# A change to a kernel

A Trainium2 kernel in Tile. Each change is traced through the code before it is run; then its result is given, and at the end why.

## The inputs

From the reference program:

~~~python
D_MODEL = 1024
BATCH = 1
SEQ = 256
DEPTH = 2
D_FF = 2816
CHUNK = 128
A_GROUPS = 8
A_GROUP_DIM = 128
A_WIDTH = A_GROUPS * A_GROUP_DIM
B_HEAD_DIM = 64
B_WIDTH = D_MODEL
B_HEADS = B_WIDTH // B_HEAD_DIM
DECAY_LORA = 64
AAA_LORA = 64
MV_LORA = 32
GATE_WIDTH = 2 * D_MODEL
SHIFT_WIDTH_FIRST = 3 * B_WIDTH + DECAY_LORA + AAA_LORA
SHIFT_WIDTH_REST = SHIFT_WIDTH_FIRST + MV_LORA
IN_WIDTH_FIRST = GATE_WIDTH + 2 * A_WIDTH + SHIFT_WIDTH_FIRST
IN_WIDTH_REST = GATE_WIDTH + 2 * A_WIDTH + SHIFT_WIDTH_REST
NORM_EPS = 1e-6
LN_EPS = 1e-5
GN_EPS = 64e-5
kernel_name = "hybrid_gmlp_rwkv7_macaron"
_first_inputs = setup_inputs
_narrow_inputs = setup_inputs
~~~

The reference program's inputs, by name, type and shape:

~~~text
x: float32 [1, 256, 1024]
w_in_first: float32 [1024, 7296]
mu_first: float32 [3200]
w_in_rest: float32 [1, 1024, 7328]
mu_rest: float32 [1, 3232]
rwkv_v0: float32 [1, 1024]
rwkv_v2: float32 [1, 32, 1024]
ffn1_norm: float32 [2, 1024]
ffn1_w_gu: float32 [2, 1024, 5632]
ffn1_w_down: float32 [2, 2816, 1024]
mix_norm: float32 [2, 1024]
sgu_ln_g: float32 [2, 1024]
sgu_ln_b: float32 [2, 1024]
sgu_w_s: float32 [2, 8, 128, 128]
sgu_b_s: float32 [2, 8, 128]
rwkv_w0: float32 [2, 1024]
rwkv_w2: float32 [2, 64, 1024]
rwkv_a0: float32 [2, 1024]
rwkv_a2: float32 [2, 64, 1024]
rwkv_k_k: float32 [2, 1024]
rwkv_k_a: float32 [2, 1024]
rwkv_r_k: float32 [2, 16, 64]
rwkv_gn_g: float32 [2, 1024]
rwkv_gn_b: float32 [2, 1024]
w_proj_a: float32 [2, 1024, 1024]
w_proj_b: float32 [2, 1024, 1024]
w_out: float32 [2, 1024, 1024]
ffn2_norm: float32 [2, 1024]
ffn2_w_gu: float32 [2, 1024, 5632]
ffn2_w_down: float32 [2, 2816, 1024]
final_norm: float32 [1024]
~~~

## The kernel

This version passes the check below. Parts that the changes do not touch are left out, as marked.

~~~python
import math
from contextlib import ExitStack
import concourse.bass as bass
import concourse.tile as tile
from concourse import mybir
from concourse.masks import make_identity
from concourse._compat import with_exitstack
F32 = mybir.dt.float32
F32R = mybir.dt.float32r
AF = mybir.ActivationFunctionType
ALU = mybir.AluOpType
AX = mybir.AxisListType
PSUM = bass.MemoryType.PSUM
P = 128
D = 1024
NK = D // P
NTB = 2
KAPPA = math.exp(-0.5)
NORM_EPS = 1e-6
LN_EPS = 1e-5
GN_EPS = 64e-5
RAW_BUFS = 3
HL_BUFS = 4
Z_BUFS = 10
W_BUFS = 19
LD_BUFS = 2
T_BUFS = 8
V_MU, V_MUT, V_MUV, V_A0, V_KK, V_KA, V_RK, V_GG, V_GB, V_BS, V_V0, V_N = (
    0, 24, 25, 26, 34, 42, 50, 58, 66, 74, 82, 90)
class Trunk:
    def __init__(self, ctx, tc, a, out):
# ... lines 32 to 34 left out
        pool = lambda name, bufs, **k: ctx.enter_context(tc.tile_pool(name=name, bufs=bufs, **k))
# ... lines 36 to 44 left out
    def nm(self, s):
        self.uid += 1
        return f"{s}_{self.uid}"
    def zt(self, shape, dt=F32):
        return self.zp.tile(shape, dt, tag="z", name=self.nm("z"))
    def wt(self, shape, dt=F32):
        return self.zp.tile(shape, dt, tag="w", name=self.nm("w"), bufs=W_BUFS)
    def ld(self, shape):
        return self.zp.tile(shape, F32, tag="ld", name=self.nm("ld"), bufs=LD_BUFS)
    def tt(self, shape, dt=F32):
        return self.tp.tile(shape, dt, tag="t", name=self.nm("t"))
    def st(self, shape, tag, bufs=None):
        return self.sp.tile(shape, F32, tag=tag, name=self.nm(tag), bufs=bufs)
    def gp(self):
        return self.gps.tile([P, 512], F32, tag="g", name=self.nm("g"))
    def mp(self):
        return self.mps.tile([P, 512], F32, tag="m", name=self.nm("m"))
    def ht(self, alloc=None):
        alloc = alloc or self.zt
        return [[alloc([P, 4, NTB * P], F32R) for _ in range(2)] for _ in range(2)]
    def first_consts(self):
        nc, cp = self.nc, self.cp
        self.ident = cp.tile([P, P], F32, name="ident")
        make_identity(nc, self.ident)
        self.mhalf = cp.tile([P, 1], F32, name="mhalf")
        nc.gpsimd.memset(self.mhalf, -0.5)
    def consts(self):
        nc, cp = self.nc, self.cp
        self.blk1 = cp.tile([P, P], F32, name="blk1")
# ... lines 74 to 79 left out
        self.tri2 = cp.tile([P, P], F32, name="tri2")
        nc.gpsimd.affine_select(out=self.tri2, in_=self.blk1, compare_op=ALU.is_ge, fill=0.0, base=0,
                                pattern=[[1, P]], channel_multiplier=-1)
        self.mask = cp.tile([P, P], F32, name="mask")
# ... lines 84 to 89 left out
        self.cent = cp.tile([P, P], F32, name="cent")
        nc.vector.scalar_tensor_tensor(self.cent, self.blk1, -1.0 / 64, self.ident, ALU.mult, ALU.add)
        self.vec, self.omm, self.omka, self.hka = [], [], [], []
    def layer_vectors(self, l):
        nc, a = self.nc, self.a
        rows = self.zt([P, P])
# ... lines 96 to 108 left out
        ps = self.mp()
        nc.tensor.transpose(ps[:, :P], rows, self.ident)
        vec = self.cp.tile([P, V_N], F32, name=f"vec{l}")
        nc.vector.tensor_copy(vec, ps[:, :V_N])
        omm = self.cp.tile([P, 26], F32, name=f"omm{l}")
        nc.vector.tensor_scalar(omm, vec[:, 0:26], -1.0, 1.0, ALU.mult, ALU.add)
        omka = self.cp.tile([P, 8], F32, name=f"omka{l}")
        nc.vector.tensor_scalar(omka, vec[:, V_KA:V_KA + 8], -0.5, 1.0, ALU.mult, ALU.add)
        hka = self.cp.tile([P, 8], F32, name=f"hka{l}")
# ... lines 118 to 124 left out
    def col_units(self, w, c0, n=512, nk=2):
        v = w[:, c0:c0 + n].rearrange("(k p) c -> p k c", p=P)
        return [(v[:, k:k + nk, :], nk, n) for k in range(0, w.shape[0] // P, nk)]
    def plan(self):
# ... lines 129 to 139 left out
        for l in range(self.depth):
            w_in = a["w_in_first"] if l == 0 else a["w_in_rest"][l - 1]
            def ffn(n):
                for c in self.gu_order:
                    u.extend(self.col_units(a[f"{n}_w_gu"][l], 512 * c))
                u.extend(self.col_units(a[f"{n}_w_down"][l], 0, 1024, 1))
            ffn("ffn1")
            G, U, V, R = 0, 2048, 3072, 4096
# ... lines 148 to 170 left out
    def pump(self):
        nc = self.nc
        with self.tc.high_priority(offset=2000):
            while self.n_load < min(len(self.units), self.n_used + RAW_BUFS + HL_BUFS - 1):
                ap, nk, n = self.units[self.n_load]
                t = self.wp.tile([P, nk, n], F32, tag="wr", name=self.nm("wr"), bufs=RAW_BUFS)
# ... lines 177 to 183 left out
    def emit_split(self):
        nc = self.nc
        ap, nk, n = self.units[self.n_split]
        raw = self.raw.pop(self.n_split)
        hi = self.wp.tile([P, nk, n], F32R, tag="wh", name=self.nm("wh"))
        lo = self.wp.tile([P, nk, n], F32R, tag="wl", name=self.nm("wl"))
        nc.scalar.copy(hi, raw)
        nc.vector.tensor_tensor(lo, raw, hi.bitcast(F32), ALU.subtract)
        self.split[self.n_split] = (hi, lo)
        self.n_split += 1
    def take(self):
        while self.n_split <= self.n_used:
            self.pump()
        r = self.split.pop(self.n_used)
        self.n_used += 1
        self.pump()
        return r
    def mm3(self, ps, xh, xl, wh, wl, first, last):
        mm = self.nc.tensor.matmul
        mm(ps, lhsT=xh, rhs=wh, start=first, stop=False)
        mm(ps, lhsT=xh, rhs=wl, start=False, stop=False)
        mm(ps, lhsT=xl, rhs=wh, start=False, stop=last)
    def chunk_a(self, x, token_first):
        xh, xl = x
        ps = [self.gp() for _ in range(NTB)]
        def go(tb, u, k0):
            hi, lo = u
            for k in range(2):
                kt = k0 + k
                ts = slice(tb * P, tb * P + P)
                self.mm3(ps[tb], xh[kt // 4][:, kt % 4, ts], xl[kt // 4][:, kt % 4, ts], hi[:, k, :], lo[:, k, :],
                         kt == 0, kt == NK - 1)
        if token_first:
            us = []
            for i in range(4):
                us.append(self.take())
                go(0, us[i], 2 * i)
            for i in range(4):
                go(1, us[i], 2 * i)
        else:
            for i in range(4):
                u = self.take()
                for tb in range(NTB):
                    go(tb, u, 2 * i)
        return ps
    def chunk_b(self, x):
        xh, xl = x
        ps = [self.gp().rearrange("p (i t) -> p i t", i=2) for _ in range(2)]
        mm = self.nc.tensor.matmul
# ... lines 233 to 245 left out
    def block_b(self, x):
        xh, xl = x
        ps = self.gp()[:, 0:256]
        hi, lo = self.take()
        mm = self.nc.tensor.matmul
        for kt in range(NK):
            mm(ps, lhsT=hi[:, kt, :], rhs=xh[kt // 4][:, kt % 4, :], start=kt == 0, stop=False)
            mm(ps, lhsT=hi[:, kt, :], rhs=xl[kt // 4][:, kt % 4, :], start=False, stop=False)
            mm(ps, lhsT=lo[:, kt, :], rhs=xh[kt // 4][:, kt % 4, :], start=False, stop=kt == NK - 1)
        return ps
    def transpose_split(self, src, xh, xl, tb):
        nc = self.nc
        n = src.shape[1] // P
        ps = self.mp()
        for i in range(n):
            nc.tensor.transpose(ps[:, i * P:(i + 1) * P], src[:, i * P:(i + 1) * P], self.ident)
        pv = ps.rearrange("p (k t) -> p k t", t=P)[:, :n, :]
        hi = xh[:, :n, tb * P:tb * P + P]
        lo = xl[:, :n, tb * P:tb * P + P]
        nc.scalar.copy(hi, pv)
        nc.vector.tensor_tensor(lo, pv, hi.bitcast(F32), ALU.subtract)
    def bcast(self, vec, alloc=None, queue=None):
        t = (alloc or self.ld)([P, D])
        (queue or self.nc.gpsimd).dma_start(t, vec.partition_broadcast(P))
        return t
    def norm_begin(self):
        self.ss = [self.st([P, 2], "ss") for _ in range(NTB)]
        self.h = [None] * NTB
    def norm_half(self, tb, j, g):
        nc = self.nc
        if j == 0:
            self.h[tb] = self.zt([P, D])
        js = slice(512 * j, 512 * j + 512)
        x = self.x[tb][:, js]
        nc.scalar.activation(self.tt([P, 512]), x, AF.Square, scale=1.0 / 32, accum_out=self.ss[tb][:, j:j + 1])
        nc.vector.tensor_tensor(self.h[tb][:, js], x, g[:, js], ALU.mult)
    def norm_scale(self, tb):
        nc, h = self.nc, self.h[tb]
        r = self.st([P, 1], "rs")
        nc.vector.tensor_scalar(r, self.ss[tb][:, 0:1], self.ss[tb][:, 1:2], NORM_EPS, ALU.add, ALU.add)
        nc.gpsimd.tensor_tensor(r, r, self.mhalf, ALU.pow)
        nc.vector.tensor_scalar(h[:, 0:512], h[:, 0:512], r, None, ALU.mult)
        nc.scalar.mul(h[:, 512:1024], h[:, 512:1024], r)
        return h
    def norm_finish(self, tb, xt):
        h = self.norm_scale(tb)
        for j in range(2):
            self.transpose_split(h[:, 512 * j:512 * j + 512], xt[0][j], xt[1][j], tb)
    def ffn(self, l, n, ht, before, after, aside=None):
        nc, dff = self.nc, self.dff
        nkd = dff // P
        gates = {}
        aT = []
        def put_act(t, k0, k1):
            aT.append((k0, k1, t))
        for ci, c in enumerate(self.gu_order):
            ps = self.chunk_a(ht, ci == 0)
            if ci == 2 and aside:
                aside()
            c0, c1 = 512 * c, 512 * c + 512
# ... lines 306 to 332 left out
        ps = [[self.gp() for _ in range(2)] for _ in range(NTB)]
        def go(tb, u, kt):
            hi, lo = u
            ts = slice(tb * P, tb * P + P)
            xh, xl = act[kt]
            for j in range(2):
                js = slice(512 * j, 512 * j + 512)
                self.mm3(ps[tb][j], xh[:, ts], xl[:, ts], hi[:, 0, js], lo[:, 0, js], kt == 0, kt == nkd - 1)
        tail = min(HL_BUFS, nkd)
# ... lines 342 to 353 left out
    def residual(self, tb, ps, scale, after):
        nc = self.nc
        if tb == 0:
            self.norm_begin()
        for j in range(2):
            s = self.x[tb][:, 512 * j:512 * j + 512]
            nc.vector.scalar_tensor_tensor(s, ps[j], scale, s, ALU.mult, ALU.add)
            self.norm_half(tb, j, self.g)
        self.save_x(tb)
        after(tb)
    def load_x(self, queues):
        self.x = [self.wt([P, D]) for _ in range(NTB)]
        for tb in range(NTB):
            queues[tb].dma_start(self.x[tb], self.xsrc[tb])
    def save_x(self, tb):
        if tb == 0:
            self.n_x += 1
        if self.n_x < 3 * self.depth:
            self.xsrc[tb] = self.xspill[self.n_x % 2][tb]
            self.nc.gpsimd.dma_start(self.xsrc[tb], self.x[tb])
    def sgu_weights(self, l):
# ... lines 375 to 380 left out
        for h in range(2):
            ps = self.mp()
            for i in range(4):
                nc.tensor.transpose(ps[:, i * P:(i + 1) * P], ws[:, 4 * h + i, :], self.ident)
            nc.scalar.copy(wsT[:, 4 * h:4 * h + 4, :].rearrange("p g t -> p (g t)"), ps)
        return wsT
    def sgu_v_half(self, st, j, ps):
        nc = self.nc
        if j == 0:
            st["v"], st["u"] = [], []
            st["s"] = [self.st([P, 2, 6], "bsv") for _ in range(NTB)]
        st["v"].append(self.zt([P, NTB, 512]))
        for tb in range(NTB):
            v = st["v"][j][:, tb, :]
            nc.scalar.activation(v, ps[tb], AF.Gelu_apprx_tanh)
            nc.vector.bn_stats(st["s"][tb][:, j, :], v)
    def sgu_v_norm(self, l, st):
# ... lines 398 to 400 left out
        for tb in range(NTB):
            mv = self.st([P, 2], "mv")
            nc.vector.bn_aggr(mv, st["s"][tb].rearrange("p a b -> p (a b)"))
            r = self.st([P, 1], "rs")
            nc.vector.tensor_scalar(r, mv[:, 1:2], LN_EPS, None, ALU.add)
            nc.gpsimd.tensor_tensor(r, r, self.mhalf, ALU.pow)
            for j in range(2):
                v = st["v"][j][:, tb, :]
                js = slice(512 * j, 512 * j + 512)
                nc.vector.tensor_scalar(v, v, mv[:, 0:1], r, ALU.subtract, ALU.mult)
                nc.vector.tensor_tensor(v, v, g[:, js], ALU.mult)
                nc.gpsimd.tensor_tensor(v, v, b[:, js], ALU.add)
    def sgu_u_half(self, st, ps):
        nc = self.nc
        u = self.zt([P, NTB, 512])
        st["u"].append(u)
        for tb in range(NTB):
            nc.scalar.activation(u[:, tb, :], ps[tb], AF.Gelu_apprx_tanh)
    def sgu_mix(self, l, st):
        nc = self.nc
        wsT = st["wsT"]
        yT = [[], []]
        bs = self.vec[l][:, V_BS:V_BS + 8]
        for j in range(2):
            for p in range(2):
                yT[p].append(self.zt([P, 4, NTB * P], F32R))
            for tb in range(NTB):
                ps = self.mp()
                for i in range(4):
                    nc.tensor.matmul(ps[:, i * P:(i + 1) * P], lhsT=wsT[:, 4 * j + i, :],
                                     rhs=st["v"][j][:, tb, i * P:(i + 1) * P], start=True, stop=True)
                for i in range(4):
                    g = 4 * j + i
                    u = st["u"][j][:, tb, i * P:(i + 1) * P]
                    nc.vector.scalar_tensor_tensor(u, ps[:, i * P:(i + 1) * P], bs[:, g:g + 1], u, ALU.add, ALU.mult)
                self.transpose_split(st["u"][j][:, tb, :], yT[0][j], yT[1][j], tb)
        return yT
    def shift(self, l, o, ps, col, rows=slice(0, P)):
        nc = self.nc
        nc.scalar.mul(o, ps, self.omm[l][rows, col:col + 1])
        nc.vector.scalar_tensor_tensor(o[:, 1:256], ps[:, 0:255], self.vec[l][rows, col:col + 1], o[:, 1:256],
                                       ALU.mult, ALU.add)
    def rwkv_tail(self, l, ht, st):
        nc = self.nc
        ps = self.block_b(ht)
# ... lines 446 to 451 left out
        if l:
            ps = self.block_b(ht)
            self.shift(l, wd[96:128, :], ps[96:128, :], V_MUV, slice(96, 128))
        st["ec"] = self.st([P, 8, 4], "ec", 1)
    def rwkv_cols(self, l, ht, j, g):
        ps = self.chunk_b(ht)
        o = (self.zt if g else self.wt)([P, 4, 256])
        for i in range(4):
            self.shift(l, o[:, i, :], ps[i // 2][:, i % 2, :], V_MU + 8 * j + 4 * g + i)
        return o
    def rwkv_rates(self, l, g, st, gr):
        nc, a = self.nc, self.a
        V = self.vec[l]
        mm = nc.tensor.matmul
        k_, v_ = gr["k"], gr["v"]
        TTm = nc.vector.tensor_tensor
        gs = slice(512 * g, 512 * g + 512)
        lw = self.ld([P, 2, 512])
        nc.gpsimd.dma_start(lw[0:64, 0, :], a["rwkv_w2"][l][:, gs])
        nc.gpsimd.dma_start(lw[64:65, 0, :], a["rwkv_w0"][l].rearrange("(o d) -> o d", o=1)[:, gs])
        nc.gpsimd.dma_start(lw[64:128, 1, :], a["rwkv_a2"][l][:, gs])
        if l:
            nc.gpsimd.dma_start(lw[96:128, 0, :], a["rwkv_v2"][l - 1][:, gs])
        pn = self.mp().rearrange("p (b h) -> p b h", h=8)[:, 0:NTB, :]
        for q in range(2):
            sq = self.tt([P, 2, 256])
            for i in range(2):
                c = V_KK + 4 * g + 2 * q + i
                nc.scalar.activation(sq[:, i, :], k_[:, 2 * q + i, :], AF.Square, scale=V[:, c:c + 1])
                for tb in range(NTB):
                    h = 4 * q + 2 * i
                    mm(pn[:, tb, h:h + 2], lhsT=sq[:, i, tb * P:tb * P + P], rhs=self.blk1[:, 0:P:64],
                       start=True, stop=True)
        rn = self.st([P, NTB, 8], "rn", 2)
        nc.vector.tensor_scalar(rn, pn, 1e-24, None, ALU.max)
        nc.gpsimd.tensor_tensor(rn, rn, self.mhalf.rearrange("p (a b) -> p a b", b=1).broadcast_to([P, NTB, 8]),
                                ALU.pow)
        gr["rn"] = rn
        sg = self.wt([P, NTB, 512])
        for tb in range(NTB):
            ps = self.mp()
            mm(ps, lhsT=st["wd"][0:65, tb * P:tb * P + P], rhs=lw[0:65, 0, :], start=True, stop=True)
            nc.scalar.activation(sg[:, tb, :], ps, AF.Tanh, scale=0.5)
            nc.vector.tensor_scalar(sg[:, tb, :], sg[:, tb, :], 0.5, 0.5, ALU.mult, ALU.add)
        gr["sg"] = sg
        gr["at"] = []
        for q in range(2):
            hp0 = 4 * g + 2 * q
            ps = self.mp().rearrange("p (i t) -> p i t", i=2)
            at = self.tt([P, 2, 256])
            for i in range(2):
                hs = slice((2 * q + i) * P, (2 * q + i) * P + P)
                mm(ps[:, i, :], lhsT=lw[64:128, 1, hs], rhs=st["ad"][64:128, :], start=True, stop=True)
                nc.scalar.activation(at[:, i, :], ps[:, i, :], AF.Tanh, scale=0.5,
                                     bias=V[:, V_A0 + hp0 + i:V_A0 + hp0 + i + 1])
            gr["at"].append(at)
        for q in range(2 if l else 0):
            hp0 = 4 * g + 2 * q
            v2 = v_[:, 2 * q:2 * q + 2, :]
            ps = self.mp().rearrange("p (i t) -> p i t", i=2)
            vm = self.tt([P, 2, 256])
            for i in range(2):
                hs = slice((2 * q + i) * P, (2 * q + i) * P + P)
                mm(ps[:, i, :], lhsT=lw[96:128, 0, hs], rhs=st["wd"][96:128, :], start=True, stop=True,
                   tile_position=(96, 0))
                nc.scalar.activation(vm[:, i, :], ps[:, i, :], AF.Tanh, scale=0.5,
                                     bias=V[:, V_V0 + hp0 + i:V_V0 + hp0 + i + 1])
            d = self.tt([P, 2, 256])
            nc.gpsimd.dma_start(d, self.vspill[g][:, 2 * q:2 * q + 2, :])
            TTm(d, d, v2, ALU.subtract)
            nc.vector.scalar_tensor_tensor(d, vm, 1.0, d, ALU.add, ALU.mult)
            nc.vector.scalar_tensor_tensor(v2, d, 0.5, v2, ALU.mult, ALU.add)
        if l == 0 and self.depth > 1:
            nc.gpsimd.dma_start(self.vspill[g], v_)
    def rwkv_pairs(self, l, g, st, gr):
        nc = self.nc
        V = self.vec[l]
        mm = nc.tensor.matmul
        TTm = nc.vector.tensor_tensor
        c8 = lambda t: t.rearrange("p i (c s) -> p (i c) s", s=64)
        jb, jk = g, 1 - g
        for q in range(2):
            hp0 = 4 * g + 2 * q
            k2, r2 = (gr[n][:, 2 * q:2 * q + 2, :] for n in ("k", "r"))
            at, rn = gr["at"][q], gr["rn"]
            ps = self.mp().rearrange("p (i t) -> p i t", i=2)
            for i in range(2):
                hs = slice((2 * q + i) * P, (2 * q + i) * P + P)
                for tb in range(NTB):
                    mm(ps[:, i, tb * P:tb * P + P], lhsT=gr["sg"][:, tb, hs], rhs=self.tri2, start=True, stop=True)
            E, Ei = self.tt([P, 2, 256]), self.tt([P, 2, 256])
            nc.scalar.activation(E, ps, AF.Exp, scale=-KAPPA)
            nc.scalar.activation(Ei, ps, AF.Exp, scale=KAPPA)
            nc.gpsimd.tensor_copy(st["ec"][:, hp0:hp0 + 2, :],
                                  E.rearrange("p i (c s) -> p i c s", s=64)[:, :, :, 63])
            rx = self.tt([P, NTB, 4, 64])
            for tb in range(NTB):
                nc.scalar.copy(rx[:, tb], rn[:, tb, 4 * q:4 * q + 4].rearrange("p (h o) -> p h o", o=1)
                               .broadcast_to([P, 4, 64]))
            kk = self.tt([P, 2, 256])
            ps = self.mp().rearrange("p (i t) -> p i t", i=2)
            for i in range(2):
                for tb in range(NTB):
                    mm(ps[:, i, tb * P:tb * P + P], lhsT=rx[:, tb, 2 * i:2 * i + 2, :].rearrange("p h c -> p (h c)"),
                       rhs=self.ident, start=True, stop=True)
                nc.vector.scalar_tensor_tensor(kk[:, i, :], k2[:, i, :], V[:, V_KK + hp0 + i:V_KK + hp0 + i + 1],
                                               ps[:, i, :], ALU.mult, ALU.mult)
            KR = self.wt([P, 2, 4, 2, 64])
            KR8 = KR.rearrange("p i c j s -> p (i c) j s")
            nc.gpsimd.tensor_copy(KR8[:, :, 0, 0:1], c8(kk)[:, :, 0:1])
            TTm(KR8[:, :, 0, 1:64], c8(kk)[:, :, 1:64], c8(E)[:, :, 0:63], ALU.mult)
            TTm(KR8[:, :, 1, :], c8(r2), c8(E), ALU.mult)
            bk = self.wt([P, 2, 4, 2, 64])
            bk8 = bk.rearrange("p i c j s -> p (i c) j s")
            nc.vector.scalar_tensor_tensor(kk, at, 1.0, kk, ALU.add, ALU.mult)
            nc.vector.scalar_tensor_tensor(bk8[:, :, jb, :], c8(kk), -0.5, c8(Ei), ALU.mult, ALU.mult)
            for i in range(2):
                c = hp0 + i
                nc.scalar.activation(at[:, i, :], at[:, i, :], AF.Identity, bias=self.omka[l][:, c:c + 1],
                                     scale=self.hka[l][:, c:c + 1])
            TTm(at, at, k2, ALU.mult)
            TTm(bk8[:, :, jk, :], c8(at), c8(Ei), ALU.mult)
            for i in range(2):
                G = self.wt([P, 8, P])
                ps2 = [self.mp().rearrange("p (u t) -> p u t", t=P) for _ in range(2)]
                for c in range(4):
                    for par in range(2):
                        rs = slice(64 * par, 64 * par + 64)
                        mm(ps2[par][:, c, :], lhsT=bk[rs, i, c, :, :].rearrange("p j s -> p (j s)"),
                           rhs=KR[rs, i, c, :, :].rearrange("p j s -> p (j s)"), start=True, stop=True)
                for par in range(2):
                    TTm(G[:, 4 * par:4 * par + 4, :], ps2[par],
                        self.mask.rearrange("p (o t) -> p o t", o=1).broadcast_to([P, 4, P]), ALU.mult)
                gr["G"].append(G)
            BK = self.zp.tile([P, 2, 3, P], F32, tag="bk", name=self.nm("bk"), bufs=4)
            for i in range(2):
                ps = self.mp().rearrange("p (c k) -> p c k", k=P)
                for c in range(3):
                    nc.tensor.transpose(ps[:, c, :], bk[:, i, c, :, :].rearrange("p j s -> p (j s)"), self.ident)
                nc.vector.tensor_copy(BK[:, i, :, :], ps[:, 0:3, :])
            gr["KR"].append(KR)
            gr["BK"].append(BK)
    def rwkv_values(self, l, g, gr):
        nc = self.nc
        V = self.vec[l]
        mm = nc.tensor.matmul
        jk = 1 - g
        for q in range(2):
            r2, v2 = (gr[n][:, 2 * q:2 * q + 2, :] for n in ("r", "v"))
            VS = self.wt([P, 2, 4, P])
            ps = self.mp().rearrange("p (i b k) -> p i b k", i=2, k=P)
            for i in range(2):
                for tb in range(NTB):
                    mm(ps[:, i, tb, :], lhsT=v2[:, i, tb * P:tb * P + P], rhs=self.cent, start=True, stop=True)
            for h in range(2):
                nc.vector.tensor_copy(VS[64 * jk:64 * jk + 64, :, h::2, :], ps[64 * h:64 * h + 64])
            gr["VS"].append(VS)
            at = gr["at"][q]
            for i in range(2):
                c = V_RK + 4 * g + 2 * q + i
                nc.vector.scalar_tensor_tensor(at[:, i, :], r2[:, i, :], V[:, c:c + 1], at[:, i, :],
                                               ALU.mult, ALU.mult)
            ps = self.mp()
            mm(ps, lhsT=self.blk1, rhs=at.rearrange("p i t -> p (i t)"), start=True, stop=True)
            nc.vector.tensor_tensor(at, ps.rearrange("p (i t) -> p i t", i=2), v2, ALU.mult)
            nc.gpsimd.dma_start(self.bspill[g][:, 2 * q:2 * q + 2, :], at)
    def rwkv_inverse(self, grs):
        nc = self.nc
        TTm = nc.vector.tensor_tensor
        flat = lambda t: t.rearrange("p a b -> p (a b)")
        bx = self.wt([P, 32, 32])
        for g in range(2):
            for i in range(4):
                for b in range(2):
                    rs = slice(64 * g + 32 * b, 64 * g + 32 * b + 32)
                    nc.scalar.copy(bx[rs, :, 8 * i:8 * i + 8].rearrange("p t u -> p u t"),
                                   grs[g]["G"][i][rs, :, 32 * b:32 * b + 32])
        bl = self.wt([P, 32, 32])
        nc.vector.transpose(flat(bl), flat(bx))
        T = self.wt([P, 32, 32])
        nc.gpsimd.memset(T, 1.0)
        nc.gpsimd.affine_select(out=T, in_=T, compare_op=ALU.is_equal, fill=0.0, base=0,
                                pattern=[[1, 32], [-1, 32]], channel_multiplier=0)
        for s in range(31):
            n, m = 31 - s, s + 1
            tmp = self.st([P, 256], "nr", 1)[:, :n * m].rearrange("p (a b) -> p a b", b=m)
            TTm(tmp, bl[:, s + 1:32, s:s + 1].broadcast_to([P, n, m]),
                T[:, s:s + 1, 0:m].broadcast_to([P, n, m]), ALU.mult)
            TTm(T[:, s + 1:32, 0:m], T[:, s + 1:32, 0:m], tmp, ALU.add)
        Tt, Tn = bx, bl
        nc.vector.transpose(flat(Tt), flat(T))
        nc.vector.transpose(Tn, T.rearrange("p t s -> p s t"))
        pb = T
        for h in range(2):
            ps = [self.mp().rearrange("p (u s) -> p u s", s=32) for _ in range(2)]
            for u in range(16 * h, 16 * h + 16):
                for g in range(2):
                    r0, r1 = slice(64 * g, 64 * g + 32), slice(64 * g + 32, 64 * g + 64)
                    nc.tensor.matmul(ps[g][r1, u - 16 * h, :], lhsT=grs[g]["G"][u // 8][r0, u % 8, 32:64],
                                     rhs=Tn[r0, :, u], start=True, stop=True, tile_position=(64 * g, 64 * g + 32))
            for g in range(2):
                r1 = slice(64 * g + 32, 64 * g + 64)
                nc.scalar.copy(pb[r1, 16 * h:16 * h + 16, :], ps[g][r1])
        for h in range(2):
            ps = [self.mp().rearrange("p (u s) -> p u s", s=32) for _ in range(2)]
            for u in range(16 * h, 16 * h + 16):
                for g in range(2):
                    r0, r1 = slice(64 * g, 64 * g + 32), slice(64 * g + 32, 64 * g + 64)
                    nc.tensor.matmul(ps[g][r0, u - 16 * h, :], lhsT=pb[r1, u, :], rhs=Tt[r1, :, u],
                                     start=True, stop=True, tile_position=(64 * g + 32, 64 * g))
            for g in range(2):
                r0 = slice(64 * g, 64 * g + 32)
                for i in range(2 * h, 2 * h + 2):
                    nc.scalar.copy(grs[g]["G"][i][r0, :, 32:64], ps[g][r0, 8 * (i - 2 * h):8 * (i - 2 * h) + 8, :])
        for g in range(2):
            for i in range(4):
                for b in range(2):
                    rs = slice(64 * g + 32 * b, 64 * g + 32 * b + 32)
                    nc.scalar.copy(grs[g]["G"][i][rs, :, 32 * b:32 * b + 32],
                                   Tt[rs, :, 8 * i:8 * i + 8].rearrange("p t u -> p u t"))
    def rwkv_chain(self, st, grs, out):
        nc = self.nc
        mm = nc.tensor.matmul
        TTm = nc.vector.tensor_tensor
        Sd, Sc = [None, None], [None, None]
        for c in range(4):
            Sd_old = list(Sd)
            R = [None, None]
            ps2 = [self.mp() for _ in range(2)]
            for h in range(8):
                for g, gr in enumerate(grs):
                    rb, rk = slice(64 * g, 64 * g + 64), slice(64 - 64 * g, 128 - 64 * g)
                    i, par = h // 2, h % 2
                    mm(ps2[g][rb, 64 * h:64 * h + 64], lhsT=gr["G"][i][rk, 4 * par + c, 0:64],
                       rhs=gr["VS"][i // 2][rk, i % 2, c, 64 * par:64 * par + 64], start=h == 0, stop=c == 0,
                       skip_group_check=True)
            for g, gr in enumerate(grs):
                rb = slice(64 * g, 64 * g + 64)
                for i in range(4 if c else 0):
                    mm(ps2[g][rb, P * i:P * i + P], lhsT=gr["KR"][i // 2][:, i % 2, c, 0, :], rhs=Sd[g][:, i, :],
                       start=False, stop=True, skip_group_check=True)
                R[g] = self.tt([P, 512])
                nc.scalar.copy(R[g][rb, :], ps2[g][rb, :])
            ps2 = [self.mp() for _ in range(2)]
            for h in range(8):
                for g, gr in enumerate(grs):
                    rb = slice(64 * g, 64 * g + 64)
                    i, par = h // 2, h % 2
                    mm(ps2[g][rb, 64 * h:64 * h + 64], lhsT=gr["G"][i][rb, 4 * par + c, 0:64],
                       rhs=R[g][rb, 64 * h:64 * h + 64], start=True, stop=True)
            for g, gr in enumerate(grs):
                rb = slice(64 * g, 64 * g + 64)
                for q in range(2):
                    nc.scalar.copy(gr["VS"][q][rb, :, c, :],
                                   ps2[g][rb, 256 * q:256 * q + 256].rearrange("p (i k) -> p i k", i=2))
            for g, gr in enumerate(grs):
                if c == 3:
                    break
                ps = self.mp().rearrange("p (i v) -> p i v", v=64)[:, 0:4, :]
                for h in range(8):
                    i, par = h // 2, h % 2
                    hs = slice(64 * par, 64 * par + 64)
                    mm(ps[hs, i, :], lhsT=gr["BK"][i // 2][:, i % 2, c, hs], rhs=gr["VS"][i // 2][:, i % 2, c, hs],
                       start=True, stop=True)
                ec = st["ec"][:, 4 * g:4 * g + 4, c:c + 1].broadcast_to([P, 4, 64])
                old, new = Sc[g], self.st([P, 4, 64], "state", 4)
                if old is None:
                    TTm(new, ps, ec, ALU.mult)
                else:
                    TTm(new, ps, old, ALU.add)
                    TTm(new, new, ec, ALU.mult)
                Sc[g] = new
                Sd[g] = self.tt([P, 4, P])
                nc.gpsimd.memset(Sd[g], 0.0)
                nc.vector.tensor_copy(Sd[g][0:64, :, 0:64], new[0:64])
                nc.scalar.copy(Sd[g][64:128, :, 64:128], new[64:128])
            for g, gr in enumerate(grs):
                rows = slice(64 * (c % 2), 64 * (c % 2) + 64)
                ps = self.mp()
                for h in range(8):
                    i, par = h // 2, h % 2
                    hs = slice(64 * par, 64 * par + 64)
                    mm(ps[rows, 64 * h:64 * h + 64], lhsT=gr["G"][i][:, 4 * par + c, 64:128],
                       rhs=gr["VS"][i // 2][:, i % 2, c, hs], start=h == 0, stop=c == 0, skip_group_check=True)
                if c:
                    for i in range(4):
                        mm(ps[rows, P * i:P * i + P], lhsT=gr["KR"][i // 2][:, i % 2, c, 1, :], rhs=Sd_old[g][:, i, :],
                           start=False, stop=True, skip_group_check=True)
                for q in range(2):
                    nc.scalar.copy(gr["VS"][q][rows, :, c - c % 2, :],
                                   ps[rows, 256 * q:256 * q + 256].rearrange("p (i k) -> p i k", i=2))
            if c >= 2:
                for g in range(2):
                    out(g, c - 2)
    def rwkv_out(self, l, g, tb, gr, yT):
        nc = self.nc
        TTm = nc.vector.tensor_tensor
        V = self.vec[l]
        ts = slice(tb * P, tb * P + P)
        bv = self.tt([P, 4, P])
        nc.gpsimd.dma_start(bv, self.bspill[g][:, :, ts])
        ys = [gr["VS"][q][:, :, 2 * tb, :].rearrange("p i (h v) -> p i h v", v=64) for q in range(2)]
        sq = self.tt([P, 8, 64])
        for q in range(2):
            nc.scalar.activation(sq[:, 4 * q:4 * q + 4, :].rearrange("p (i h) v -> p i h v", h=2), ys[q], AF.Square)
        v = self.st([P, 8], "gv")
        nc.vector.tensor_reduce(v, sq, AX.X, ALU.add)
        nc.gpsimd.tensor_scalar(v, v, 1.0 / 64, GN_EPS, ALU.mult, ALU.add)
        nc.gpsimd.tensor_tensor(v, v, self.mhalf.broadcast_to([P, 8]), ALU.pow)
        y = sq
        for q in range(2):
            TTm(y[:, 4 * q:4 * q + 4, :].rearrange("p (i h) v -> p i h v", h=2), ys[q],
                v[:, 4 * q:4 * q + 4].rearrange("p (i h o) -> p i h o", h=2, o=1).broadcast_to([P, 2, 2, 64]), ALU.mult)
        y2 = y.rearrange("p h v -> p (h v)")
        ps = self.mp().rearrange("p (i t) -> p i t", t=P)
        for i in range(4):
            nc.tensor.transpose(ps[:, i, :], y2[:, i * P:(i + 1) * P], self.ident)
        z = self.tt([P, 4, P])
        for i in range(4):
            c = 4 * g + i
            nc.scalar.activation(z[:, i, :], ps[:, i, :], AF.Identity, bias=V[:, V_GB + c:V_GB + c + 1],
                                 scale=V[:, V_GG + c:V_GG + c + 1])
        TTm(z, z, bv, ALU.add)
        hi, lo = yT[0][g][:, :, ts], yT[1][g][:, :, ts]
        nc.scalar.copy(hi, z)
        TTm(lo, z, hi.bitcast(F32), ALU.subtract)
    def mixers(self, l, ht, before, after):
        nc = self.nc
        sg, rw = {}, {}
        grs = [dict(KR=[], BK=[], VS=[], G=[]) for _ in range(2)]
        self.sgu_v_half(sg, 0, self.chunk_a(ht, True))
        self.rwkv_tail(l, ht, rw)
        for g in range(2):
            for j, n in ((1, "k"), (0, "r"), (2, "v")):
                grs[g][n] = self.rwkv_cols(l, ht, j, g)
            self.rwkv_rates(l, g, rw, grs[g])
            self.rwkv_pairs(l, g, rw, grs[g])
            if g == 0:
                self.rwkv_values(l, 0, grs[0])
        self.sgu_v_half(sg, 1, self.chunk_a(ht, False))
        for j in range(2):
            self.sgu_u_half(sg, self.chunk_a(ht, False))
        self.sgu_v_norm(l, sg)
        sg["wsT"] = self.sgu_weights(l)
        yaT = self.sgu_mix(l, sg)
        with self.tc.high_priority(offset=0):
            self.rwkv_inverse(grs)
        self.rwkv_values(l, 1, grs[1])
        ybT = self.ht(self.wt)
        self.rwkv_chain(rw, grs, lambda g, tb: self.rwkv_out(l, g, tb, grs[g], ybT))
        m = self.gate(ht)
        for j in range(2):
            ps = self.chunk_a(yaT, False)
            for tb in range(NTB):
                nc.vector.scalar_tensor_tensor(m[j][:, tb, :], m[j][:, tb, :], 1.0, ps[tb], ALU.add, ALU.mult)
        gb = self.gate(ht)
        before()
        mT = [[], []]
        for j in range(2):
            ps = self.chunk_a(ybT, j == 0)
            for p in range(2):
                mT[p].append(self.zt([P, 4, NTB * P], F32R))
            for tb in range(NTB):
                nc.vector.scalar_tensor_tensor(gb[j][:, tb, :], gb[j][:, tb, :], 1.0, ps[tb], ALU.add, ALU.mult)
                nc.vector.tensor_tensor(m[j][:, tb, :], m[j][:, tb, :], gb[j][:, tb, :], ALU.add)
                self.transpose_split(m[j][:, tb, :], mT[0][j], mT[1][j], tb)
        ps = [self.chunk_a(mT, True) for _ in range(2)]
        for tb in range(NTB):
            self.residual(tb, [ps[0][tb], ps[1][tb]], 0.5, after)
    def gate(self, ht):
        t = []
        for j in range(2):
            ps = self.chunk_a(ht, False)
            t.append(self.zt([P, NTB, 512]))
            for tb in range(NTB):
                self.nc.scalar.activation(t[j][:, tb, :], ps[tb], AF.Tanh, scale=0.5)
        return t
    def build(self):
        nc, a = self.nc, self.a
        xin = a["x"].rearrange("b s d -> (b s) d")
        self.xsrc = [xin[tb * P:tb * P + P, :] for tb in range(NTB)]
        self.n_x = 0
        dram = lambda name, shape: self.dp.tile(shape, F32, name=name)
        self.xspill = [[dram(f"xspill{i}{tb}", [P, D]) for tb in range(NTB)] for i in range(2)]
        self.vspill = [dram(f"vspill{g}", [P, 4, 256]) for g in range(2)]
        self.bspill = [dram(f"bspill{g}", [P, 4, 256]) for g in range(2)]
        self.plan()
        state = {}
        def before(vec):
            def f(first=False):
                if first:
                    self.load_x((nc.sync, nc.scalar))
                self.g = self.bcast(vec, self.wt, nc.sync if first else nc.gpsimd)
                state["ht"] = None
                if not first:
                    self.load_x((nc.gpsimd, nc.gpsimd))
            return f
        def after(tb):
            if state["ht"] is None:
                state["ht"] = self.ht()
            self.norm_finish(tb, state["ht"])
        def last(tb):
            h = self.norm_scale(tb)
            for j in range(2):
                nc.sync.dma_start(self.out[tb * P:tb * P + P, 512 * j:512 * j + 512], h[:, 512 * j:512 * j + 512])
        with self.tc.high_priority(offset=8000):
            before(a["ffn1_norm"][0])(True)
            self.first_consts()
            self.norm_begin()
# ... lines 861 to 865 left out
        def tables():
            self.consts()
            for l in range(self.depth):
                self.layer_vectors(l)
        for l in range(self.depth):
            self.ffn(l, "ffn1", state["ht"], before(a["mix_norm"][l]), after, None if l else tables)
            self.mixers(l, state["ht"], before(a["ffn2_norm"][l]), after)
            if l + 1 < self.depth:
                self.ffn(l, "ffn2", state["ht"], before(a["ffn1_norm"][l + 1]), after)
            else:
                self.ffn(l, "ffn2", state["ht"], before(a["final_norm"]), last)
@with_exitstack
def trunk_kernel(ctx: ExitStack, tc: tile.TileContext, names, aps, out):
    Trunk(ctx, tc, dict(zip(names, aps)), out).build()
_INS = ["x", "w_in_first", "mu_first", "w_in_rest", "mu_rest", "rwkv_v0", "rwkv_v2", "ffn1_norm", "ffn1_w_gu",
# ... lines 881 to 883 left out
def kernel(**inputs):
# ... lines 885 to 888 left out
    from concourse.bass_utils import run_bass_kernel_spmd as _run
    nc = _bacc.Bacc("TRN2", target_bir_lowering=False, num_devices=1)
    arrays, args = {}, []
    for name in _INS:
        arr = _np.ascontiguousarray(inputs[name])
        arrays[f"in_{name}_dram"] = arr
        args.append(nc.dram_tensor(f"in_{name}_dram", arr.shape, _mybir.dt.from_np(arr.dtype),
                                   kind="ExternalInput").ap())
    b, s, d = inputs["x"].shape
    out = nc.dram_tensor("out_0_dram", (b * s, d), _mybir.dt.float32, kind="ExternalOutput").ap()
    with _tile.TileContext(nc) as tc:
        trunk_kernel(tc, _INS, args, out)
    r = _run(nc, [arrays], core_ids=[0])
    return r.results[0]["out_0_dram"].reshape(b, s, d)
~~~

## The check

Each version is built for the chip and then run in the instruction-level simulator with its race detector on. The run must end, and the outputs must be finite and agree with the reference within bounds. A version can fail by a data race, a semaphore race, a deadlock, NaN or inf, wrong values, a read of memory that it has not written, or a refusal by the build. The simulator fills memory that was never written with NaN and refuses most reads of bytes that still belong to an earlier tile. Tile gives a tile its slot at its first write; tiles of one tag take their slots in the order in which the code first writes them, while other ready work may be reordered; a deadlock over slots is found when the kernel is built.

## Change 1, to the kernel above

~~~diff
--- before.py
+++ after.py
@@ -673,100 +673,98 @@
         nc = self.nc
         mm = nc.tensor.matmul
         TTm = nc.vector.tensor_tensor
-        Sd, Sc = [None, None], [None, None]
+        heads = [(i, par) for i in range(4) for par in range(2)]
+        S = [[None, None] for _ in range(4)]
+        rows = lambda b: slice(64 * b, 64 * b + 64)
+        two = lambda n: [self.mp().rearrange("p (i v) -> p i v", v=64)[:, 0:n, :] for _ in range(2)]
+        def given(c):
+            ps = two(4)
+            for i, par in heads:
+                for g, gr in enumerate(grs):
+                    last = mm(ps[par][rows(g), i, :], lhsT=gr["G"][i][rows(1 - g), 4 * par + c, 0:64],
+                              rhs=gr["VS"][i // 2][rows(1 - g), i % 2, c, rows(par)], start=i == 0, stop=c == 0,
+                              skip_group_check=True)
+            return ps, last.ins
+        ps_next, _ = given(0)
         for c in range(4):
-            Sd_old = list(Sd)
-            R = [None, None]
-            ps2 = [self.mp() for _ in range(2)]
-            for h in range(8):
+            ps = ps_next
+            for i in range(4 if c else 0):
                 for g, gr in enumerate(grs):
-                    rb, rk = slice(64 * g, 64 * g + 64), slice(64 - 64 * g, 128 - 64 * g)
-                    i, par = h // 2, h % 2
-                    mm(ps2[g][rb, 64 * h:64 * h + 64], lhsT=gr["G"][i][rk, 4 * par + c, 0:64],
-                       rhs=gr["VS"][i // 2][rk, i % 2, c, 64 * par:64 * par + 64], start=h == 0, stop=c == 0,
-                       skip_group_check=True)
+                    for par in range(2):
+                        mm(ps[par][rows(g), i, :], lhsT=gr["KR"][i // 2][rows(par), i % 2, c, 0, :],
+                           rhs=S[c][g][rows(par), i, :], start=False, stop=True, skip_group_check=True)
+            R = self.tt([P, 2, 4, 64])
+            for par in range(2):
+                nc.scalar.copy(R[:, par], ps[par])
+            ps = [self.mp() for _ in range(2)]
+            for i, par in heads:
+                for g, gr in enumerate(grs):
+                    h = 2 * i + par
+                    mm(ps[g][rows(g), 64 * h:64 * h + 64], lhsT=gr["G"][i][rows(g), 4 * par + c, 0:64],
+                       rhs=R[rows(g), par, i, :], start=True, stop=True)
             for g, gr in enumerate(grs):
-                rb = slice(64 * g, 64 * g + 64)
-                for i in range(4 if c else 0):
-                    mm(ps2[g][rb, P * i:P * i + P], lhsT=gr["KR"][i // 2][:, i % 2, c, 0, :], rhs=Sd[g][:, i, :],
-                       start=False, stop=True, skip_group_check=True)
-                R[g] = self.tt([P, 512])
-                nc.scalar.copy(R[g][rb, :], ps2[g][rb, :])
-            ps2 = [self.mp() for _ in range(2)]
-            for h in range(8):
-                for g, gr in enumerate(grs):
-                    rb = slice(64 * g, 64 * g + 64)
-                    i, par = h // 2, h % 2
-                    mm(ps2[g][rb, 64 * h:64 * h + 64], lhsT=gr["G"][i][rb, 4 * par + c, 0:64],
-                       rhs=R[g][rb, 64 * h:64 * h + 64], start=True, stop=True)
-            for g, gr in enumerate(grs):
-                rb = slice(64 * g, 64 * g + 64)
                 for q in range(2):
-                    nc.scalar.copy(gr["VS"][q][rb, :, c, :],
-                                   ps2[g][rb, 256 * q:256 * q + 256].rearrange("p (i k) -> p i k", i=2))
+                    nc.scalar.copy(gr["VS"][q][rows(g), :, c, :],
+                                   ps[g][rows(g), 256 * q:256 * q + 256].rearrange("p (i k) -> p i k", i=2))
+            if c < 3:
+                ps_next, last = given(c + 1)
             for g, gr in enumerate(grs):
                 if c == 3:
                     break
                 ps = self.mp().rearrange("p (i v) -> p i v", v=64)[:, 0:4, :]
-                for h in range(8):
-                    i, par = h // 2, h % 2
-                    hs = slice(64 * par, 64 * par + 64)
-                    mm(ps[hs, i, :], lhsT=gr["BK"][i // 2][:, i % 2, c, hs], rhs=gr["VS"][i // 2][:, i % 2, c, hs],
-                       start=True, stop=True)
+                with self.tc.issue_after(last):
+                    for i, par in heads:
+                        mm(ps[rows(par), i, :], lhsT=gr["BK"][i // 2][:, i % 2, c, rows(par)],
+                           rhs=gr["VS"][i // 2][:, i % 2, c, rows(par)], start=True, stop=True)
                 ec = st["ec"][:, 4 * g:4 * g + 4, c:c + 1].broadcast_to([P, 4, 64])
-                old, new = Sc[g], self.st([P, 4, 64], "state", 4)
-                if old is None:
+                new = self.st([P, 4, 64], "state", 4)
+                if c:
+                    TTm(new, ps, S[c][g], ALU.add)
+                    TTm(new, new, ec, ALU.mult)
+                else:
                     TTm(new, ps, ec, ALU.mult)
-                else:
-                    TTm(new, ps, old, ALU.add)
-                    TTm(new, new, ec, ALU.mult)
-                Sc[g] = new
-                Sd[g] = self.tt([P, 4, P])
-                nc.gpsimd.memset(Sd[g], 0.0)
-                nc.vector.tensor_copy(Sd[g][0:64, :, 0:64], new[0:64])
-                nc.scalar.copy(Sd[g][64:128, :, 64:128], new[64:128])
-            for g, gr in enumerate(grs):
-                rows = slice(64 * (c % 2), 64 * (c % 2) + 64)
-                ps = self.mp()
-                for h in range(8):
-                    i, par = h // 2, h % 2
-                    hs = slice(64 * par, 64 * par + 64)
-                    mm(ps[rows, 64 * h:64 * h + 64], lhsT=gr["G"][i][:, 4 * par + c, 64:128],
-                       rhs=gr["VS"][i // 2][:, i % 2, c, hs], start=h == 0, stop=c == 0, skip_group_check=True)
-                if c:
-                    for i in range(4):
-                        mm(ps[rows, P * i:P * i + P], lhsT=gr["KR"][i // 2][:, i % 2, c, 1, :], rhs=Sd_old[g][:, i, :],
-                           start=False, stop=True, skip_group_check=True)
-                for q in range(2):
-                    nc.scalar.copy(gr["VS"][q][rows, :, c - c % 2, :],
-                                   ps[rows, 256 * q:256 * q + 256].rearrange("p (i k) -> p i k", i=2))
-            if c >= 2:
-                for g in range(2):
-                    out(g, c - 2)
-    def rwkv_out(self, l, g, tb, gr, yT):
+                S[c + 1][g] = new
+            if c % 2 == 0:
+                continue
+            ps = two(8)
+            for i, par in heads:
+                for g, gr in enumerate(grs):
+                    for b in range(2):
+                        mm(ps[par][rows(b), 4 * g + i, :], lhsT=gr["G"][i][:, 4 * par + c - 1 + b, 64:128],
+                           rhs=gr["VS"][i // 2][:, i % 2, c - 1 + b, rows(par)], start=i == 0 and g == 0,
+                           stop=c - 1 + b == 0, skip_group_check=True)
+            for i in range(4):
+                for g, gr in enumerate(grs):
+                    for b in range(2):
+                        for par in range(2):
+                            if c - 1 + b:
+                                mm(ps[par][rows(b), 4 * g + i, :], lhsT=gr["KR"][i // 2][rows(par), i % 2, c - 1 + b, 1, :],
+                                   rhs=S[c - 1 + b][g][rows(par), i, :], start=False, stop=True, skip_group_check=True)
+            for g in range(2):
+                y = self.tt([P, 4, 2, 64])
+                for par in range(2):
+                    nc.scalar.copy(y[:, :, par, :], ps[par][:, 4 * g:4 * g + 4, :])
+                out(g, c // 2, y)
+    def rwkv_out(self, l, g, tb, y, yT):
         nc = self.nc
         TTm = nc.vector.tensor_tensor
         V = self.vec[l]
         ts = slice(tb * P, tb * P + P)
         bv = self.tt([P, 4, P])
         nc.gpsimd.dma_start(bv, self.bspill[g][:, :, ts])
-        ys = [gr["VS"][q][:, :, 2 * tb, :].rearrange("p i (h v) -> p i h v", v=64) for q in range(2)]
+        y = y.rearrange("p i h v -> p (i h) v")
         sq = self.tt([P, 8, 64])
-        for q in range(2):
-            nc.scalar.activation(sq[:, 4 * q:4 * q + 4, :].rearrange("p (i h) v -> p i h v", h=2), ys[q], AF.Square)
+        nc.scalar.activation(sq, y, AF.Square)
         v = self.st([P, 8], "gv")
         nc.vector.tensor_reduce(v, sq, AX.X, ALU.add)
         nc.gpsimd.tensor_scalar(v, v, 1.0 / 64, GN_EPS, ALU.mult, ALU.add)
         nc.gpsimd.tensor_tensor(v, v, self.mhalf.broadcast_to([P, 8]), ALU.pow)
-        y = sq
-        for q in range(2):
-            TTm(y[:, 4 * q:4 * q + 4, :].rearrange("p (i h) v -> p i h v", h=2), ys[q],
-                v[:, 4 * q:4 * q + 4].rearrange("p (i h o) -> p i h o", h=2, o=1).broadcast_to([P, 2, 2, 64]), ALU.mult)
+        TTm(y, y, v.rearrange("p (h o) -> p h o", o=1).broadcast_to([P, 8, 64]), ALU.mult)
         y2 = y.rearrange("p h v -> p (h v)")
         ps = self.mp().rearrange("p (i t) -> p i t", t=P)
         for i in range(4):
             nc.tensor.transpose(ps[:, i, :], y2[:, i * P:(i + 1) * P], self.ident)
-        z = self.tt([P, 4, P])
+        z = sq.rearrange("p h v -> p (h v)").rearrange("p (i t) -> p i t", t=P)
         for i in range(4):
             c = 4 * g + i
             nc.scalar.activation(z[:, i, :], ps[:, i, :], AF.Identity, bias=V[:, V_GB + c:V_GB + c + 1],
@@ -798,7 +796,7 @@
             self.rwkv_inverse(grs)
         self.rwkv_values(l, 1, grs[1])
         ybT = self.ht(self.wt)
-        self.rwkv_chain(rw, grs, lambda g, tb: self.rwkv_out(l, g, tb, grs[g], ybT))
+        self.rwkv_chain(rw, grs, lambda g, tb, y: self.rwkv_out(l, g, tb, y, ybT))
         m = self.gate(ht)
         for j in range(2):
             ps = self.chunk_a(yaT, False)
~~~

### Trace

1. The diff, hunk by hunk.
- Hunk 1a, `rwkv_chain` head: `Sd`, `Sc` give way to the list `S = [[None, None] for _ in range(4)]`; `two(n)` takes two tag "m" PSUM tiles; `given(c)` opens the first accumulation with one bank per `par`, rows by `g`.
- Hunk 1b: the KR matmuls use 64-row operands and read the "state" tiles; `R` becomes one [P,2,4,64] "t" tile; `given(c+1)` is issued early and held as `ps_next`; the BK matmuls sit in `issue_after(last)`.
- Hunk 1c: the output stage runs at c=1 and c=3 in `two(8)`, fills "t" tiles `y`, and no longer writes `VS`.
- Hunk 1d, `rwkv_out`: takes `y`, scales it in place, reuses `sq` as `z`.
- Hunk 2: the lambda passes `y`.

2. List indices. `S[c + 1][g] = new` is skipped by `if c == 3: break`, so the indices are 1, 2, 3, within four entries. `S[c][g]` is read only for c≥1. `S[c-1+b]` is guarded by `if c - 1 + b`: c=1 reads S[1]; c=3 reads S[2], S[3]. Each is written earlier in code. `last` is assigned for c<3, where it is used.

3. Values of `given`. Old: head h=2i+par, output rows rb, operands on rk. New: `ps[par][rows(g), i, :]` with the same `G[i][rows(1-g), 4*par+c, 0:64]` and `VS[..][rows(1-g), i%2, c, rows(par)]`. The `VS` rows `rows(1-g)` were written by `rwkv_values` (`64*jk`, jk=1-g) for all four chunks, so reading chunk c+1 early is sound. The chain's copies touch `rows(g)` only.

4. KR term. `Sd` was block diagonal: rows 0:64 to columns 0:64, rows 64:128 to columns 64:128. For head par the product is KR[rows(par)]ᵀ·new[rows(par), i], which is the new line. `new` is written on all 128 partitions from `ps[rows(par), i, :]`, i=0..3. The removed memset and two copies fed only `Sd`. `R[:, par]` takes [128,4,64], all written by g=0 and g=1, and is read as `R[rows(g), par, i, :]`, matching old column 64h.

5. Written-bits in `given`. The Trainium skill, "PSUM — Partial Sum Buffer", states that `first_mm` clears the whole bank on the quadrants written. Bank par, g=0, i=0: start clears quadrants 0-1, writes columns 0:64. g=1, i=0: clears quadrants 2-3, disjoint. i=1..3 have no start, find clear bits and overwrite. The KR matmuls then add on set bits. Matmuls run in program order on TensorE, but whether Tile keeps the code order between disjoint columns of one tile is not visible here; the old `start=h == 0` relied on it too, and Tile tracks same-bank access by tensor.

6. Row tiles in one bank, `given`. Bank par receives g=0 (operand rows 64:128, output 0:64) and g=1 (operand rows 0:64, output 64:128). Different row tiles, one bank, but different quadrants. The same page warns that writes from different row tiles of one tiling mode collide in one bank × quadrant, and quotes the vendor more strictly as "the same bank". On quadrants this pair is disjoint.

7. Row tiles, `given` against KR. Is the same quadrant written from two row tiles with nothing between? Bank par=0, g=0, rows 0:64: `given` uses operand rows 64:128, KR uses `rows(par)` = 0:64. Bank par=1, g=1, rows 64:128: `given` rows 0:64, KR rows 64:128. So two row tiles meet on one bank × quadrant and even the same bytes. In the old code the KR matmul spanned all 128 rows, overlapping the earlier tile. What now stands between: the BK matmuls of chunk c carry `issue_after(last)`, so they are queued after the last `given(c+1)` matmul and use all 128 rows. `TTm(new, ps, ...)` waits for their completion, and the KR matmul waits by semaphore on `new`. With matmuls completing in program order, the first KR matmul for g=0 starts after every `given(c+1)` matmul has finished. The `issue_after` line closes this on the chip. Whether the race detector follows the chain through in-order completion is a residual risk. At c=0 no KR matmul exists.

8. Within KR: bank par gets only `rows(par)` operands for both g: one row tile. Second stage: `ps[g]` gets only `rows(g)` operands, each matmul with start and stop; clearing bits leaves data.

9. Output stage, `two(8)`: [P,8,64] fp32 = 2048 bytes, one bank each. Order i=0, par=0: g=0 b=0 start (quadrants 0-1), g=0 b=1 start (quadrants 2-3), g=1 column 4 without start overwrites. Later i overwrite columns 4g+i. G matmuls span 128 rows; KR ones use `rows(par)` into bank par, overlapping rows, as with full tiles. c=1: b=0 is chunk 0 with no state term, b=1 uses S[1]. Old `Sd_old` at chunk c was the state before chunk c, equal to S[c]. Rows 64b hold chunk c-1+b, token block c//2 = 0, 1. `VS` chunk c-1 still holds inputs since outputs are no longer written there. The old call order `out(g, c-2)` read `VS[.., 2*tb]`, the same tokens.

10. `rwkv_out`. `y[:, :, par, :]` gives head order (i h), as old `ys`. `z` overwrites `sq` after `tensor_reduce(v, sq)`; the activation depends on the transposes, on `y`, on `v`, on that reduce. Shapes: 512 = 4×128. The broadcast [P,8,64] operand and `y` both start at partition 0.

11. "state" slots, bufs 4. Writes: S1g0, S1g1, S2g0, S2g1, then S3g0 at c=2 needs S1g0 released. Its readers: KR at c=1, `TTm` at c=1, output stage at c=1. None depends on S3, but the output stage needs "m" slots, allocated earlier in write order than c=2's tiles. No cycle.

12. "m" slots. The pool depth is set in `__init__`, which is left out. Held: `ps_next` (2 tiles) is released only after KR and the `R` copies of c+1, which need `new`, which needs one BK tile. So 3 are needed there. At c=1 `ps_next` is held while `two(8)` (2 more) is written. Both are filled interleaved: 4 live. Both are copied into `y` for g=0, then `out(0)` takes a fifth `mp` while g=1's copies are pending; those copies need only a "t" slot for `y` g=1, first written after `y`, `bv`, `sq` of g=0, so the pair can release before the transpose tile is granted. Minimum depth is thus 4. `ffn` holds four "g" tiles, so of 8 banks "m" has at most 4; the old code needed 2. A depth of 4 fits exactly; less would deadlock.

13. With depth 4: c=2's second-stage tiles follow the `out` transposes in write order; those release through `z`, needing no later tile. "t" tiles, 8 slots: R, y, bv, sq, y, bv, sq = 7, with `Sd` and `z` gone; the `at` tiles are released by `rwkv_values`. No shortage.

14. Weighing. Values, indices and written-bits match. The riskiest access is the KR matmul onto banks opened from another row tile, closed by `with self.tc.issue_after(last)`; next comes the exact fit of four "m" tiles, resting on an unprinted depth. No fault is certain on the printed lines; the forecast is a pass.

Verdict before the run: it passes the check (chance of passing: 66 in 100).

### Result

The version passed the check. It also gave the right result on a Trainium2 chip.

## Why change 1 passed

A near version failed with a data race:

~~~text
PsumBankConflict: PSUM bank conflict (core 0): PE WRITE(m_661_3685) and the earlier PE WRITE(m_661_3685) both use PSUM bank 6, partitions 0-31, and nothing orders them: the earlier instruction is PE instruction #2231 and engine PE is only synchronized with PE instructions through #2210. PSUM collision: two Tensor Engine matmuls from different row tiles (stationary operands at SBUF partitions 64 and 0, tiling mode 64x64) write the same PSUM bank quadrant (partitions 0-63 and 0-63) without ordering. The PE array runs different row tiles of one tiling mode concurrently; on trn2 this is NRT error 1004 (PSUM_COLLISION) at 4 or more fp32 columns per matmul and silently wrong sums at 1-2 columns.
[cut]
~~~

From that version to this one:

~~~diff
--- before.py
+++ after.py
@@ -678,11 +678,15 @@
         rows = lambda b: slice(64 * b, 64 * b + 64)
         two = lambda n: [self.mp().rearrange("p (i v) -> p i v", v=64)[:, 0:n, :] for _ in range(2)]
-        for c in range(4):
+        def given(c):
             ps = two(4)
             for i, par in heads:
                 for g, gr in enumerate(grs):
-                    mm(ps[par][rows(g), i, :], lhsT=gr["G"][i][rows(1 - g), 4 * par + c, 0:64],
-                       rhs=gr["VS"][i // 2][rows(1 - g), i % 2, c, rows(par)], start=i == 0, stop=c == 0,
-                       skip_group_check=True)
+                    last = mm(ps[par][rows(g), i, :], lhsT=gr["G"][i][rows(1 - g), 4 * par + c, 0:64],
+                              rhs=gr["VS"][i // 2][rows(1 - g), i % 2, c, rows(par)], start=i == 0, stop=c == 0,
+                              skip_group_check=True)
+            return ps, last.ins
+        ps_next, _ = given(0)
+        for c in range(4):
+            ps = ps_next
             for i in range(4 if c else 0):
                 for g, gr in enumerate(grs):
@@ -703,11 +707,14 @@
                     nc.scalar.copy(gr["VS"][q][rows(g), :, c, :],
                                    ps[g][rows(g), 256 * q:256 * q + 256].rearrange("p (i k) -> p i k", i=2))
+            if c < 3:
+                ps_next, last = given(c + 1)
             for g, gr in enumerate(grs):
                 if c == 3:
                     break
                 ps = self.mp().rearrange("p (i v) -> p i v", v=64)[:, 0:4, :]
-                for i, par in heads:
-                    mm(ps[rows(par), i, :], lhsT=gr["BK"][i // 2][:, i % 2, c, rows(par)],
-                       rhs=gr["VS"][i // 2][:, i % 2, c, rows(par)], start=True, stop=True)
+                with self.tc.issue_after(last):
+                    for i, par in heads:
+                        mm(ps[rows(par), i, :], lhsT=gr["BK"][i // 2][:, i % 2, c, rows(par)],
+                           rhs=gr["VS"][i // 2][:, i % 2, c, rows(par)], start=True, stop=True)
                 ec = st["ec"][:, 4 * g:4 * g + 4, c:c + 1].broadcast_to([P, 4, 64])
                 new = self.st([P, 4, 64], "state", 4)
~~~

The weakest place is the first accumulation in `rwkv_chain`. Bank `ps[0]`, output `rows(0)`, is written by the `G` matmul with operands on `rows(1 - g)` = 64:128 and by the `KR` matmul with operands on `rows(par)` = 0:64; bank `ps[1]` at g=1 has the mirror pair. The rule stands in the Trainium skill, "PSUM — Partial Sum Buffer", and in the message: matmuls from different row tiles of one tiling mode must not write one bank × quadrant unless something orders them.

The near version wrote the `G` matmuls directly before the `KR` matmuls. Those wait on `S[c][g]`, whose semaphore chain reached TensorE "through #2210" only, short of the earlier write #2231. The message gives operands at SBUF partitions 64 and 0 and output partitions 0-63, which fits g=0, par=0; no other pair of 64x64 matmuls in the printed code writes partitions 0-63 of one "m" tile from operands at partitions 64 and 0.

This version has the same matmul lines. `ps_next, last = given(c + 1)` writes them earlier, and `with self.tc.issue_after(last)` queues the `BK` matmuls behind the last of them. `TTm(new, ps, ...)` waits for the `BK` matmuls and the `KR` matmul waits for `new`, so the wait now covers every `given` matmul of that chunk. The kernel before the change needed none of this: its `KR` operand spanned 128 rows against `Sd`.

The trace in hindsight. Step 7 decided it: it named both colliding pairs (par=0, g=0 and par=1, g=1) and followed the order from `issue_after(last)` through `new` to the `KR` matmul.

The result settles step 7's doubt, since the race detector accepted that chain, and step 12's, since the build found no slot deadlock with `ps_next` held. Step 12 rested on the left-out `__init__` and inferred the depth of "m"; step 5 rested on an unseen ordering by Tile of matmuls into one tile. Step 6's pair in different quadrants of one bank raised no conflict, and the chip run gave the right result.

To carry over. When a 128-row matmul is split into 64-row matmuls that accumulate in PSUM, list for each bank × quadrant the operand start partitions of its writers. Where they differ between matmuls of one tiling mode, check that a semaphore chain from the earlier matmul, or from one queued behind it, reaches the later one, or that an explicit drain stands between them.
